# A change to a kernel

A Trainium2 kernel in Tile. Each change is traced through the code before it is run; then its result is given, and at the end why.

## The inputs

From the reference program:

~~~python
D_MODEL = 2048
BATCH = 1
SEQ = 256
DEPTH = 1
BRANCH_WIDTH = 1024
N_BRANCH = 3
GLA_HEADS = 4
GLA_DK = 128
GLA_DV = 256
GLA_RANK = 16
GLA_TAU = 16.0
GLA_CHUNK = 64
SWA_Q_HEADS = 16
SWA_KV_HEADS = 2
SWA_HEAD_DIM = 64
SWA_WINDOW = 128
MOBA_HEADS = 8
MOBA_HEAD_DIM = 128
MOBA_BLOCK = 256
MOBA_TOPK = 3
MOBA_Q_CHUNK = 16
DEEPNORM_ALPHA = (2 * DEPTH) ** 0.25
DEEPNORM_BETA = (8 * DEPTH) ** -0.25
LN_EPS = 1e-5
RMS_EPS = 1e-6
IN_SPLITS = (
    GLA_HEADS * GLA_DK, GLA_HEADS * GLA_DK, GLA_HEADS * GLA_DV, GLA_RANK, BRANCH_WIDTH,
    SWA_Q_HEADS * SWA_HEAD_DIM, SWA_KV_HEADS * SWA_HEAD_DIM, SWA_KV_HEADS * SWA_HEAD_DIM, BRANCH_WIDTH,
    MOBA_HEADS * MOBA_HEAD_DIM, MOBA_HEADS * MOBA_HEAD_DIM, MOBA_HEADS * MOBA_HEAD_DIM, BRANCH_WIDTH,
    N_BRANCH * D_MODEL,
)
VALUE_SEGMENTS = (2, 7, 11)
D_IN = sum(IN_SPLITS)
_first_inputs = first_inputs
_narrow_inputs = first_inputs
MIX_WIDTH = D_MODEL
CONV_CH = MIX_WIDTH // 2
CONV_GROUPS = 8
CHUNK = 64
def setup_inputs(seed=0):
    out = dict(first_inputs(seed))
    for name, value in second_inputs(seed + 1).items():
        if name != "x":
            out[name + "_2"] = value
    for name, value in third_inputs(seed + 2).items():
        if name != "x":
            out[name + "_3"] = value
    return out
def setup_inputs(seed=0):
    import zlib
    import numpy as np
    out = dict(_drawn_inputs(seed))
    spreads = {}
    factors = {'swa_sinks': 3.647, 'b_i_3': 6.288}
    for name, (base, spread) in spreads.items():
        noise = np.random.default_rng([zlib.crc32(name.encode()), seed]).standard_normal(out[name].shape)
        drawn = base * np.exp(spread * noise) if base else spread * noise
        out[name] = __import__('jax').numpy.asarray(drawn.astype(out[name].dtype))
    for name, factor in factors.items():
        out[name] = (out[name] * factor).astype(out[name].dtype)
    return out
~~~

## The kernel

This version passes the check below. Parts that the changes do not touch are left out, as marked.

~~~python
import math
from contextlib import ExitStack
import numpy as np
import concourse.bass as bass
import concourse.tile as tile
from concourse import mybir
F32 = mybir.dt.float32
F32R = mybir.dt.float32r
I32 = mybir.dt.int32
AF = mybir.ActivationFunctionType
ALU = mybir.AluOpType
AX = mybir.AxisListType
D = 2048
T = 256
KT = 16
ALPHA = 2.0 ** 0.25
NEG = -(2.0 ** 100)
LEVELS = (64, 32, 16, 8, 4, 2, 1)
def _units(w):
    K, C = w.shape
    v = w.reshape(K // 256, 2, 128, C // 512, 512).transpose(3, 0, 2, 1, 4)
    return v.reshape(-1, 128, 1024)
def _units_n(w, n):
    K, C = w.shape
    kk = 1024 // n
# ... lines 26 to 32 left out
def _cols(v):
    return np.ascontiguousarray(v.reshape(-1, 128).T)
# ... lines 35 to 38 left out
    return np.take(w, order, axis=axis).reshape(s)
# ... lines 40 to 47 left out
    up = np.where(i[None, :] > i[:, None], 0.0, NEG)
# ... lines 49 to 57 left out
        first = (i % (2 * hs)) < hs
        m.append((seg[:, None] == seg[None, :]) & first[:, None] & ~first[None, :])
    m.append(np.eye(128, dtype=bool))
    return cf, np.concatenate(m, 1).astype(np.int32)
SUPER3 = [[0, 1, 2], [3, 4, 5], [6, 7, 8], [9, 10, 11], [12, 13], [14, 15]]
SUPER2 = [[0, 1, 2], [3, 4, 5], [6, 7, 8], [9, 10]]
# ... lines 64 to 72 left out
def pack(inp):
# ... lines 74 to 106 left out
    for c in range(2):
        s = slice(c * 512, c * 512 + 512)
        u += [_units(cgate[:, s]), _units(cval[:, s])]
    for c in range(2):
        s = slice(c * 512, c * 512 + 512)
# ... lines 112 to 118 stand in the diff
            u += [_units(wgu[:, f * 512:f * 512 + 512]), _units(wgu[:, 5632 + f * 512:5632 + f * 512 + 512])]
        else:
            u.append(_units(wd[SUPER2[f][0] * 512:(SUPER2[f][-1] + 1) * 512]))
# ... lines 122 to 132 left out
    a["ln2_r_2"] = np.concatenate([g["ln2_g_2"], g["ln2_b_2"]], 0)
    w = g["w_in_3"][0]
    sp = np.cumsum([0, 768, 768, 768, 512, 64, 8, 768, 768, 768, 768, 6, 6, 512, 512, 512])
    (qa, ka, va, qi, ki, wi, qm, km, vm, om, im, fm, qc, kc, vc) = [w[:, sp[i]:sp[i + 1]] for i in range(15)]
    u = [_units(qi), _units_n(np.concatenate([ki, ki], 1), 128), _units(np.concatenate([qm, km], 1)),
# ... lines 138 to 144 stand in the diff
            u.append(_units(wu[:, f * 512:f * 512 + 512]))
        else:
            u.append(_units(wd[SUPER3[f][0] * 512:(SUPER3[f][-1] + 1) * 512]))
    a["w3"] = np.concatenate(u, 0)
# ... lines 149 to 156 stand in the diff
    d = i[:, None] - i[None, :]
    a["dist"] = np.concatenate([d, d + 128, d], 1)
    a["ln1_r_3"] = np.concatenate([g["ln1_g_3"], g["ln1_b_3"]], 0)
    a["ln2_r_3"] = np.concatenate([g["ln2_g_3"], g["ln2_b_3"]], 0)
    return a
class Engine:
    def __init__(self, B, key, eng):
        self.B, self.key, self.eng = B, key, eng
# ... lines 165 to 173 left out
class Engines:
    def __init__(self, B, nc):
        self.tensor, self.vector = Engine(B, "P", nc.tensor), Engine(B, "V", nc.vector)
        self.scalar, self.gpsimd = Engine(B, "A", nc.scalar), Engine(B, "G", nc.gpsimd)
        self.sync = nc.sync
class Side:
    def __init__(self, gen, now):
# ... lines 181 to 202 stand in the diff
        self.urgent, self.sides, self.fill = [], [], []
        self.units, self.i_dma, self.i_split, self.i_use = [], 0, 0, 0
        self.live, self.hl, self.used = {}, {}, {}
    def account(self, key, op, a, k):
# ... lines 207 to 209 left out
        psum = any(x.space == bass.MemoryType.PSUM for x in ins + [out])
        if key == "P":
            if op == "matmul":
                rhs = a[2]
                m = rhs.free_size()
                c = max(m, 256) / 2400.0 if rhs.dtype == F32R else max(m, 128) * 4 / 2400.0
                if m == 1:
                    c = 0.11
            else:
# ... lines 219 to 225 stand in the diff
            if fn is not None and fn != self.act_set:
                self.act_set = fn
                c += 1.283
        elif key == "V":
# ... lines 230 to 236 stand in the diff
        end = max(self.clk[key], ready) + c
        self.clk[key] = end
        if self.cur is not None:
            self.cur.ready = end + self.HOP
    def can(self, s):
        e, now = s.next, self.clk["P"]
        if e == "P":
            return s.ready <= now and self.free_bank()
# ... lines 245 to 252 stand in the diff
        self.pick = "V" if s.next in ("V", "F") or (s.next == "*" and self.clk["V"] < self.clk["A"]) else "A"
        self.cur, before = s, self.cur
        try:
            s.next = next(s.gen)
            while isinstance(s.next, Side) and s.next.done:
# ... lines 258 to 263 left out
        self.cur = before
# ... lines 265 to 281 left out
    def tick(self):
        while True:
            moved = False
            for s in self.active():
                self.start(s)
                if not s.done and not s.blocked() and s.next is not None and self.can(s):
                    self.advance(s)
                    moved = True
            self.sweep()
            if not moved:
                return
    def wait(self, *sides):
        while not all(s.done for s in sides):
# ... lines 295 to 311 left out
    def add_urgent(self, gen):
        return self._add(self.urgent, gen)
    def add_fill(self, gen):
        return self._add(self.fill, gen)
    def copy(self, out, in_, scale=None):
        if self.pick == "V":
            if scale is None:
                self.nc.vector.tensor_copy(out, in_)
            else:
                self.nc.vector.tensor_scalar(out, in_, scale, None, op0=ALU.mult)
        elif scale is None:
            self.nc.scalar.copy(out, in_)
        else:
            self.nc.scalar.activation(out, in_, AF.Copy, scale=scale)
# ... lines 326 to 328 left out
    def page(self, shape, dt=F32):
        return self.pp.tile(shape, dt, name=self.name("pg"), tag="pg")
    def scr(self, shape, dt=F32):
        return self.ps.tile(shape, dt, name=self.name("sc"), tag="sc")
    def small(self, shape, dt=F32):
        return self.pq.tile(shape, dt, name=self.name("sm"), tag="sm")
    def const(self, shape, dt=F32, tag=None):
        n = self.name("cst")
        return self.pc.tile(shape, dt, name=n, tag=tag or n)
    def bank(self):
        return self.pm.tile([128, 512], F32, name=self.name("mb"), tag="mb")
# ... lines 340 to 356 stand in the diff
            self.base = self.used.pop(self.i_split - self.HL, 0.0)
            nc.scalar.copy(hi[:, :n], t[:, :n])
            self.base = max(self.base, self.clk["A"])
# ... lines 360 to 369 stand in the diff
        nc = self.nc
        nb = (cols + 255) // 256
        banks = [self.bank() for _ in range(nb)]
        per = 1024 // max(cols, 32) if cols != 32 else nk
        nblk = max(1, cols // 128)
# ... lines 375 to 380 stand in the diff
                for cb in range(nblk):
                    c = kk * cols + cb * 128
                    o = banks[cb // 2][:M, (cb % 2) * 256:(cb % 2) * 256 + 256]
                    for t, (wt, xt) in enumerate(((hi, xh), (hi, xl), (lo, xh))):
                        nc.tensor.matmul(o, wt[:, c:c + M], xt, start=(k == 0 and t == 0 and cb % 2 == 0),
                                         stop=(k == nk - 1 and t == 2), skip_group_check=True)
                    self.tick()
# ... lines 388 to 415 stand in the diff
    def kt_of(pages):
        return lambda k: (pages[k // 4][0][:, k % 4, :], pages[k // 4][1][:, k % 4, :])
# ... lines 418 to 426 stand in the diff
        t = self.small([128, n])
        nc.vector.tensor_scalar(t, v, float(scale), float(eps), op0=ALU.mult, op1=ALU.add)
        nc.gpsimd.tensor_tensor(out, t, self.mhalf.to_broadcast([128, n]), op=ALU.pow)
    def rsqrt_steps(self, out, v, scale, eps):
        nc = self.nc
        n = v.shape[-1]
        t = self.small([128, n])
# ... lines 434 to 494 stand in the diff
        nc = self.nc
        for half in range(2):
            gb = [self.page([128, 1024]) for _ in range(2)]
            for i in range(2):
                nc.sync.dma_start(gb[i], rows[i:i + 1, half * 1024:half * 1024 + 1024].to_broadcast([128, 1024]))
# ... lines 500 to 510 left out
    def plan(self, b):
        w, n = self.ap[f"w{b}"], (self.ap[f"w{b}n"], 512)
        u = [(w[i], 1024) for i in range(w.shape[0])]
        at = {1: 0, 2: 56, 3: 10}[b]
        self.units += u[:at] + [n] + u[at:]
    def load(self, name, shape, dt=F32, src=None, tag=None):
        t = self.const(shape, dt, tag)
        self.nc.sync.dma_start(t, self.ap[name] if src is None else src)
        return t
    def setup(self):
        cf = self.load("cf", list(CF.shape))
        ci = self.load("ci", list(CI.shape), I32)
        self.ident = cf[:, CF_IDENT:CF_IDENT + 128]
# ... lines 524 to 528 left out
        self.ones = cf[:, CF_MISC + 4:CF_MISC + 132]
        self.mean1k = cf[:, CF_MISC + 132:CF_MISC + 260]
# ... lines 531 to 542 stand in the diff
        for tb in range(2):
            for hf in range(2):
                self.nc.scalar.dma_start(h[tb][hf], self.ap["x"][tb, :, hf * 1024:hf * 1024 + 1024])
        return h
    def soft_rows(self, S, bias, sink=None, norm=True, P=None):
# ... lines 548 to 551 left out
        st = self.small([128, 12])
        for tb, q in enumerate((slice(0, 128), slice(128, 384))):
# ... lines 554 to 593 left out
    def attention(self, qT, kT, v0, v1, bias, out):
# ... lines 595 to 597 left out
        P = yield from self.soft_rows(S, bias)
# ... lines 599 to 602 left out
        yield "*"
# ... lines 604 to 616 stand in the diff
        aq, ak = self.page([128, 4, 256]), self.page([128, 4, 256])
        av = [self.page([128, 1024]) for _ in range(2)]
        raw_y = [[self.page([128, 4, 256]) for _ in range(2)] for _ in range(1)]
# ... lines 620 to 638 left out
        def copy_out(dst, scale):
            def ev(b):
                for i in range(2):
                    d = dst[:, 2 * i:2 * i + 2, :]
                    s = b[i].rearrange("p (a t) -> p a t", t=256)
                    if scale is None:
                        nc.scalar.copy(d, s)
                    else:
# ... lines 647 to 656 stand in the diff
            self.gemm_a(x, copy_v(av, c))
        def gla_head(h, out):
# ... lines 659 to 669 left out
            at = self.scr([128, 384])
# ... lines 671 to 789 left out
            def ev(b):
                hi, lo = pages
                s = self.page([128, 4, 256])
                for i in range(2):
                    q = slice(2 * i, 2 * i + 2)
                    nc.scalar.activation(s[:, q, :], b[i].rearrange("p (a t) -> p a t", t=256), AF.Silu)
                for i in range(2):
                    q = slice(2 * i, 2 * i + 2)
                    nc.vector.tensor_tensor(s[:, q, :], s[:, q, :], raw[:, q, :], op=ALU.mult)
                    self.split(hi[:, q, :], lo[:, q, :], s[:, q, :])
            return ev
        for raws, need in ((ya, s_gla), (yb, s_swa), (yc, s_mob)):
            for c in range(2):
                pages = self.split_pages(1)[0]
                e = ev_gate(raws[c], pages)
                def ev(b, e=e, need=need):
                    self.wait(*need)
                    e(b)
# ... lines 808 to 810 left out
        mp = []
        for m in range(4):
            acc = self.page([128, 4, 256])
            pages = self.split_pages(1)[0]
            for n in range(3):
# ... lines 816 to 822 left out
                def ev_u(b, n=n, gate=gate, acc=acc, pages=pages):
                    for i in range(2):
# ... lines 825 to 831 left out
                        if n == 2:
                            self.split(pages[0][:, q, :], pages[1][:, q, :], acc[:, q, :])
# ... lines 834 to 850 stand in the diff
                d = dst[:, 2 * i:2 * i + 2, :]
                s = b[i].rearrange("p (a t) -> p a t", t=256)
                if scale is None:
# ... lines 854 to 864 stand in the diff
        def gen(b):
# ... lines 866 to 874 left out
                        nc.vector.scalar_tensor_tensor(d, p, w, d, op0=ALU.mult, op1=ALU.add)
# ... lines 876 to 896 stand in the diff
        def take(n):
            o[0] += n
            return v2[:, o[0] - n:o[0]]
        cw, gw, cb_, cg, cbb, nw = take(248), take(96), take(8), take(8), take(8), take(1)
        l1g, l1b, l2g, l2b = take(16), take(16), take(16), take(16)
        gs = self.load("gdn_s", [128, 16], src=ap["gdn_s"].to_broadcast([128, 16]), tag="c3")
        ident, tri = self.ident, self.tri
        ch = [self.page([128, 4, 256]) for _ in range(2)]
        ca = [self.page([128, 4, 256]) for _ in range(2)]
        cy = self.split_pages(2)
# ... lines 907 to 1042 left out
        def head(hd, qT, kT, vT, out):
# ... lines 1044 to 1046 left out
            A, B = self.page([128, 4, 256]), self.page([128, 4, 256])
            N, U, WX = A[:, 0], A[:, 1], A[:, 2:4]
# ... lines 1049 to 1168 left out
        zs = [self.page([128, 4, 256]) for _ in range(2)]
        for c in range(2):
            def ev_z(b, c=c):
                for i in range(2):
                    nc.scalar.activation(zs[c][:, 2 * i:2 * i + 2, :], b[i].rearrange("p (a t) -> p a t", t=256), AF.Silu)
            self.gemm_b(x, ev_z)
            if c == 0:
                s_cn = self.add_urgent(conv_norm())
# ... lines 1177 to 1183 stand in the diff
        for c in range(2):
            for i in range(2):
# ... lines 1186 to 1195 stand in the diff
                for i in range(2):
                    nc.scalar.activation(dst[:, 2 * i:2 * i + 2, :], b[i].rearrange("p (a t) -> p a t", t=256), AF.Silu)
            return ev
        def act_up(g_, pages):
            def ev(b):
                for i in range(2):
                    q = slice(2 * i, 2 * i + 2)
                    nc.vector.tensor_tensor(g_[:, q, :], g_[:, q, :], b[i].rearrange("p (a t) -> p a t", t=256), op=ALU.mult)
                    self.split(pages[0][:, q, :], pages[1][:, q, :], g_[:, q, :])
            return ev
        def up(f):
            g_ = self.page([128, 4, 256])
            pages = self.split_pages(1)[0]
# ... lines 1209 to 1218 stand in the diff
                i = [n for n, fs in enumerate(sup) if f in fs][0]
                hid.setdefault(i, []).append(up(f))
            else:
# ... lines 1222 to 1231 stand in the diff
        o = [0]
        def take(n):
# ... lines 1234 to 1240 stand in the diff
        ident = self.ident
        seg = (slice(0, 128), slice(128, 384))
        tbs = (slice(0, 128), slice(128, 256))
        ys = self.split_pages
        y = [None] * 4
        def ykt(k):
# ... lines 1247 to 1265 left out
        def index():
            yield s_nt
            idx = self.const([128, 384])
            for hd in range(8):
                rows = slice((hd % 2) * 64, (hd % 2) * 64 + 64)
# ... lines 1271 to 1364 left out
        vp = [self.page([128, 2, 512]) for _ in range(3)]
        def val(j, tb):
# ... lines 1367 to 1376 stand in the diff
            gen = self.conv4(qkm[c], mw, c * 4)
            self.gemm_b(x, lambda b, gen=gen: s_cv.append(self.add_urgent(gen(b))))
        for c in range(3):
            self.gemm_a(x, copy_vp(c))
# ... lines 1381 to 1429 left out
        def ev_qk(c):
            def ev(b):
                for i in range(2):
                    d, s = qka[c][:, 2 * i:2 * i + 2, :], b[i].rearrange("p (a t) -> p a t", t=256)
                    if c * 4 + 2 * i < 6:
                        nc.scalar.activation(d, s, AF.Copy, scale=128 ** -0.5)
                    else:
                        nc.scalar.copy(d, s)
# ... lines 1438 to 1440 left out
        def out_split(dst, p, scale=None):
# ... lines 1442 to 1451 left out
        def ahead(hd):
# ... lines 1453 to 1459 left out
            bias = w[:, 0:384]
# ... lines 1461 to 1467 left out
            yield from out_split(ykt(hd), O[:, 0:256])
        s_a = [self.add(ahead(i)) for i in range(6)]
# ... lines 1470 to 1479 stand in the diff
            t = self.scr([128, 64])
            for i in range(2):
# ... lines 1482 to 1490 left out
        def chead(hd):
            slope = 2.0 ** (-8.0 * (hd + 1) / 4)
            Ps = []
            for m in range(2):
                rows = slice(m * 64, m * 64 + 64)
# ... lines 1496 to 1498 left out
                if m == 0:
                    yield "V"
                    w = self.page([128, 1024])
                    bias = w[:, 0:384]
# ... lines 1503 to 1525 left out
        def ev_o(c):
            def ev(b):
                self.wait(*s_m)
                for i in range(len(b)):
                    s = self.page([128, 2, 256])
                    nc.scalar.activation(s, b[i].rearrange("p (a t) -> p a t", t=256), AF.Sigmoid)
                    k = c * 4 + 2 * i
                    nc.vector.tensor_tensor(s, s, mr[k // 4][:, k % 4:k % 4 + 2, :], op=ALU.mult)
                    for j in range(2):
                        hi, lo = ykt(6 + k + j)
                        self.split(hi, lo, s[:, j, :])
            return ev
        self.gemm_b(x, ev_o(0))
        self.gemm_b(x, ev_o(1), cols=256)
# ... lines 1540 to 1552 stand in the diff
            pages = self.split_pages(1)[0]
            def ev(b):
                for i in range(2):
                    q = slice(2 * i, 2 * i + 2)
                    p = b[i].rearrange("p (a t) -> p a t", t=256)
                    nc.scalar.activation(g_[:, q, :], p, AF.Relu)
                    nc.vector.scalar_tensor_tensor(g_[:, q, :], p, 0.0, g_[:, q, :], op0=ALU.max, op1=ALU.mult)
# ... lines 1560 to 1607 stand in the diff
    nc = _bacc.Bacc("TRN2", target_bir_lowering=False, num_devices=1)
# ... lines 1609 to 1613 left out
    ap["out"] = nc.dram_tensor("out_0_dram", (2, 128, D), F32, kind="ExternalOutput").ap()
# ... lines 1615 to 1618 stand in the diff
~~~

## The check

Each version is built for the chip and then run in the instruction-level simulator with its race detector on. The run must end, and the outputs must be finite and agree with the reference within bounds. A version can fail by a data race, a semaphore race, a deadlock, NaN or inf, wrong values, a read of memory that it has not written, or a refusal by the build. The simulator fills memory that was never written with NaN and refuses most reads of bytes that still belong to an earlier tile. Tile gives a tile its slot at its first write; tiles of one tag take their slots in the order in which the code first writes them, while other ready work may be reordered; a deadlock over slots is found when the kernel is built.

## Change 1, to the kernel above

~~~diff
--- before.py
+++ after.py
@@ -112,7 +112,7 @@
         u += [_units(qw[:, s]), _units(kw[:, s]), _units(vw[:, s])]
     u.append(_units(zw))
     wo = g["w_out_2"][0]
-    u += [_units(wo[:1024]), _units(wo[1024:])]
+    u += [_units(wo[:1024, :1536]), _units(wo[1024:, :1536]), _units(wo[:, 1536:])]
     wgu, wd = g["w_gate_up_2"][0], g["w_down_2"][0]
     for kind, f in _ffn_order(SUPER2):
         if kind == "up":
@@ -138,7 +138,7 @@
          _units(np.concatenate([va, vm], 1)), _units(np.concatenate([qa, ka], 1)), _units(qc), _units(kc), _units(vc),
          _units(om[:, :512]), _units_n(om[:, 512:], 256)]
     wo = g["w_out_3"][0]
-    u += [_units(wo[:1536]), _units(wo[1536:])]
+    u += [_units(wo[:1536, :1536]), _units(wo[1536:, :1536]), _units(wo[:, 1536:])]
     wu, wd = g["w_up_3"][0], g["w_down_3"][0]
     for kind, f in _ffn_order(SUPER3):
         if kind == "up":
@@ -149,8 +149,7 @@
     a["w3n"] = _narrow(np.concatenate([wi, im, fm], 1))
     a["v3"] = np.concatenate([g["conv_m_3"][0].reshape(4, 12, 128).transpose(2, 1, 0).reshape(128, 48),
                               _cols(g["m_norm_g_3"][0]), _cols(g["c_norm_g_3"][0]),
-                              _cols(g["ln1_g_3"][0]), _cols(g["ln1_b_3"][0]),
-                              _cols(g["ln2_g_3"][0]), _cols(g["ln2_b_3"][0])], 1)
+                              _cols(g["ln1_g_3"][0]), _cols(g["ln1_b_3"][0])], 1)
     a["bif"] = np.concatenate([g["b_i_3"], g["b_f_3"]], 1)
     a["lam"] = np.concatenate([g["lam_q1_3"], g["lam_k1_3"], g["lam_q2_3"], g["lam_k2_3"]], 1)
     i = np.arange(128, dtype=np.float32)
@@ -181,22 +180,33 @@
         self.gen, self.done, self.ready, self.next, self.holds = gen, False, now, None, False
     def blocked(self):
         return isinstance(self.next, Side) and not self.next.done
+class Event(Side):
+    def __init__(self):
+        super().__init__(None, 0.0)
+    def set(self, at):
+        self.done, self.ready = True, at
 FUNC_SET = {AF.Exp: 0, AF.Ln: 1, AF.Sigmoid: 2, AF.Silu: 3, AF.Sqrt: 4}
 class Builder:
     RAW, HL, AHEAD, WINDOW = 5, 4, 3, 4
+    LATE, NEAR = 2, 1
+    ZV, HOLD = 4, 0.5
+    Z0 = ((0, 4), (4, 4), (8, 4), (12, 4))
+    Z1 = ((0, 1), (1, 1), (2, 2), (4, 4), (8, 4), (12, 4))
+    TAIL, PAGES, SCR = 4, 30, 8
+    NSPLIT = (1, 1, 2, 2, 2, 2, 2, 2, 2)
     HOP, LAG, FILL, BANKS = 0.2, 3.0, 0.8, 4
     def __init__(self, ctx, tc, ap):
         self.tc, self.ap = tc, ap
         self.nc = Engines(self, tc.nc)
         self.clk = {"P": 0.0, "V": 0.0, "A": 0.0, "G": 0.0}
         self.cur, self.base, self.act_set, self.pick = None, 0.0, None, None
-        self.n = 0
+        self.n, self.hold = 0, math.inf
         PS = bass.MemoryType.PSUM
         self.praw = ctx.enter_context(tc.tile_pool(name="praw", bufs=self.RAW))
         self.phl = ctx.enter_context(tc.tile_pool(name="phl", bufs=self.HL))
         self.pc = ctx.enter_context(tc.tile_pool(name="pc", bufs=1))
-        self.pp = ctx.enter_context(tc.tile_pool(name="pp", bufs=30))
-        self.ps = ctx.enter_context(tc.tile_pool(name="ps", bufs=8))
+        self.pp = ctx.enter_context(tc.tile_pool(name="pp", bufs=self.PAGES))
+        self.ps = ctx.enter_context(tc.tile_pool(name="ps", bufs=self.SCR))
         self.pq = ctx.enter_context(tc.tile_pool(name="pq", bufs=32))
         self.pm = ctx.enter_context(tc.tile_pool(name="pm", bufs=4, space=PS))
         self.pd = ctx.enter_context(tc.tile_pool(name="pd", bufs=self.BANKS, space=PS))
@@ -219,7 +229,7 @@
                 c = 0.109
             c += 0.002
         elif key == "A":
-            c = (0.05 if psum else 0.093) + 0.000834 * n
+            c = (0.05 if psum else 0.093) + 0.000834 * n + 0.09 * sum(isinstance(k.get(i), bass.AP) for i in ("bias", "scale"))
             if k.get("accum_out") is not None:
                 c += 0.093
             fn = FUNC_SET.get(a[2]) if op == "activation" else None
@@ -230,7 +240,7 @@
             if op in ("bn_stats", "max", "match_replace"):
                 n = max([x.free_size() for x in ins])
             two = op in ("tensor_copy", "tensor_scalar", "memset") and not psum
-            c = 0.066 + 0.001042 * n * (0.5 if two else 1.0)
+            c = 0.066 + 0.001042 * n * (0.5 if two else 1.0) + 0.06 * sum(isinstance(i, bass.AP) and i.free_size() == 1 for i in a[2:4])
         else:
             c = 0.1 + 0.0022 * n + (0.4 if k.get("op") == ALU.pow else 0.0)
         ready = self.cur.ready if self.cur is not None else self.base
@@ -245,8 +255,8 @@
         if e == "F":
             return s.ready <= now and self.clk["V"] <= now + self.FILL
         if e == "*":
-            return s.ready <= now + 0.3 and min(self.clk["A"], self.clk["V"]) <= now + self.LAG
-        return s.ready <= now + 0.3 and self.clk[e] <= now + self.LAG
+            return s.ready <= now + 0.3 and min(self.clk["A"], self.clk["V"]) <= min(now + self.LAG, self.hold)
+        return s.ready <= now + 0.3 and self.clk[e] <= min(now + self.LAG, self.hold)
     def free_bank(self):
         return sum(s.holds for s in self.urgent + self.sides) < self.BANKS
     def advance(self, s):
@@ -340,17 +350,25 @@
     def side_bank(self):
         self.cur.holds = True
         return self.pd.tile([128, 512], F32, name=self.name("sb"), tag="sb")
-    def get(self):
-        nc, u = self.nc, self.i_use
-        self.i_use += 1
-        N = len(self.units)
-        while self.i_dma < min(N, u + self.RAW + self.AHEAD):
+    def prefetch(self, upto):
+        while self.i_dma < upto:
             src, n = self.units[self.i_dma]
             t = self.praw.tile([128, 1024], F32, name=self.name("raw"), tag="raw")
-            nc.sync.dma_start(t[:, :n], src)
+            self.nc.sync.dma_start(t[:, :n], src)
             self.live[self.i_dma] = (t, n)
             self.i_dma += 1
-        while self.i_split < min(N, u + self.AHEAD + 1):
+    def get(self, more=True):
+        u = self.i_use
+        self.i_use += 1
+        if more:
+            self.ahead(u, u + self.AHEAD + 1)
+        hi, lo, at = self.hl.pop(u)
+        self.clk["P"] = max(self.clk["P"], at)
+        return hi, lo, u
+    def ahead(self, u, upto):
+        nc, N = self.nc, len(self.units)
+        self.prefetch(min(N, u + self.RAW + self.AHEAD))
+        while self.i_split < min(N, upto) and not (self.urgent and self.i_split > u + self.NEAR):
             t, n = self.live.pop(self.i_split)
             hi = self.phl.tile([128, 1024], F32R, name=self.name("hi"), tag="hi")
             lo = self.phl.tile([128, 1024], F32R, name=self.name("lo"), tag="lo")
@@ -360,10 +378,7 @@
             nc.vector.tensor_tensor(lo[:, :n], t[:, :n], hi[:, :n], op=ALU.subtract)
             self.hl[self.i_split] = (hi, lo, self.clk["V"] + self.HOP)
             self.i_split += 1
-        hi, lo, at = self.hl.pop(u)
-        self.clk["P"] = max(self.clk["P"], at)
         self.base = 0.0
-        return hi, lo, u
     def done_with(self, u):
         self.used[u] = self.clk["P"]
     def gemm_b(self, x, evict, nk=KT, cols=512, k0=0):
@@ -375,6 +390,7 @@
         M = min(cols, 128)
         k = 0
         while k < nk:
+            x(k0 + k)
             hi, lo, u = self.get()
             for kk in range(per):
                 xh, xl = x(k0 + k)
@@ -388,28 +404,48 @@
                 k += 1
             self.done_with(u)
         self.evict(evict, banks)
-    def evict(self, ev, banks):
+    def evict(self, ev, *banks):
         self.base = self.clk["P"] + self.HOP
-        ev(banks)
+        ev(*banks)
         self.base = 0.0
         self.tick()
-    def gemm_a(self, x, evict, nk=KT, k0=0):
-        nc = self.nc
+    def gemm_a(self, x, evict, nk=KT, k0=0, tail=0):
         banks = [self.bank(), self.bank()]
-        for i in range(nk // 2):
-            hi, lo, u = self.get()
+        n = nk // 2
+        def part(i, hl, kk, tb):
+            k = 2 * i + kk
+            xh, xl = x(k0 + k)
+            w = slice(kk * 512, kk * 512 + 512)
+            ts = slice(tb * 128, tb * 128 + 128)
+            for t, (xt, wt) in enumerate(((xh, hl[0]), (xh, hl[1]), (xl, hl[0]))):
+                self.nc.tensor.matmul(banks[tb], xt[:, ts], wt[:, w], start=(k == 0 and t == 0),
+                                      stop=(k == nk - 1 and t == 2), skip_group_check=True)
+            self.tick()
+        for i in range(n - tail):
+            hl = self.get()
             for kk in range(2):
-                k = 2 * i + kk
-                xh, xl = x(k0 + k)
-                w = slice(kk * 512, kk * 512 + 512)
                 for tb in range(2):
-                    ts = slice(tb * 128, tb * 128 + 128)
-                    for t, (xt, wt) in enumerate(((xh, hi), (xh, lo), (xl, hi))):
-                        nc.tensor.matmul(banks[tb], xt[:, ts], wt[:, w], start=(k == 0 and t == 0),
-                                         stop=(k == nk - 1 and t == 2), skip_group_check=True)
-                    self.tick()
-            self.done_with(u)
-        self.evict(evict, banks)
+                    part(i, hl, kk, tb)
+            self.done_with(hl[2])
+        if tail:
+            u = self.i_use
+            self.ahead(u + tail, u + tail)
+            hls = [self.get(more=False) for i in range(tail)]
+            for tb in range(2):
+                for i in range(tail):
+                    for kk in range(2):
+                        part(n - tail + i, hls[i], kk, tb)
+                    if tb == 1:
+                        self.done_with(hls[i][2])
+                        if i < tail - self.LATE:
+                            self.ahead(hls[i][2] + 1, hls[i][2] + self.HL + 1)
+                if tb == 0:
+                    self.hold = self.clk["P"] + tail * 6 * 0.215 - self.HOLD
+                    self.evict(evict, banks[0], 0)
+            self.hold = math.inf
+        else:
+            self.evict(evict, banks[0], 0)
+        self.evict(evict, banks[1], 1)
     def split_pages(self, n):
         return [(self.page([128, 4, 256], F32R), self.page([128, 4, 256], F32R)) for _ in range(n)]
     @staticmethod
@@ -418,9 +454,41 @@
     def split(self, hi, lo, src):
         self.nc.scalar.copy(hi, src)
         self.nc.vector.tensor_tensor(lo, src, hi, op=ALU.subtract)
-    def ln_stats(self, h, st, c):
-        for tb in range(2):
-            self.nc.vector.bn_stats(st[:, tb, c, :], h[tb][c // 2][:, (c % 2) * 512:(c % 2) * 512 + 512])
+    class Norm:
+        def __init__(self, B, h):
+            self.B, self.h = B, h
+            self.st = B.const([128, 2, 4, 6], tag="st")
+            self.mv, self.rs, self.nm = B.small([128, 2, 2]), B.small([128, 2]), B.small([128, 2])
+            self.mean, self.scale = [Event(), Event()], [Event(), Event()]
+        def load(self, rows):
+            B = self.B
+            self.gb = [[B.page([128, 1024]) for _ in range(2)] for _ in range(2)]
+            for i in range(2):
+                for hf in range(2):
+                    B.nc.sync.dma_start(self.gb[i][hf],
+                                        rows[i:i + 1, hf * 1024:hf * 1024 + 1024].to_broadcast([128, 1024]))
+        def stats(self, c, tb):
+            B, nc = self.B, self.B.nc
+            nc.vector.bn_stats(self.st[:, tb, c, :], self.h[tb][c // 2][:, (c % 2) * 512:(c % 2) * 512 + 512])
+            if c == 3:
+                nc.vector.bn_aggr(self.mv[:, tb, :], self.st[:, tb, :, :])
+                self.mean[tb].set(B.clk["V"])
+                B.base = B.clk["V"]
+                B.rsqrt(self.rs[:, tb:tb + 1], self.mv[:, tb, 1:2], 1.0, 1e-5)
+                self.scale[tb].set(B.clk["G"] + B.HOP)
+        def shift(self, tb):
+            self.B.nc.vector.scalar_tensor_tensor(self.nm[:, tb:tb + 1], self.mv[:, tb, 0:1], -1.0,
+                                                  self.rs[:, tb:tb + 1], op0=ALU.mult, op1=ALU.mult)
+        def apply(self, tb, c0, n):
+            nc = self.B.nc
+            i, s = c0 // 1024, slice(c0 % 1024, c0 % 1024 + n)
+            z, g, b = self.h[tb][i][:, s], self.gb[0][i][:, s], self.gb[1][i][:, s]
+            yield self.mean[tb]
+            yield "V"
+            nc.vector.scalar_tensor_tensor(z, z, self.mv[:, tb, 0:1], g, op0=ALU.subtract, op1=ALU.mult)
+            yield self.scale[tb]
+            yield "V"
+            nc.vector.scalar_tensor_tensor(z, z, self.rs[:, tb:tb + 1], b, op0=ALU.mult, op1=ALU.add)
     def rsqrt(self, out, v, scale, eps):
         nc = self.nc
         n = v.shape[-1]
@@ -434,61 +502,72 @@
         nc.vector.tensor_scalar(t, v, float(scale), float(eps), op0=ALU.mult, op1=ALU.add)
         yield "G"
         nc.gpsimd.tensor_tensor(out, t, self.mhalf.to_broadcast([128, n]), op=ALU.pow)
-    def ln_scale(self, st):
-        nc = self.nc
-        mv = self.small([128, 2, 2])
-        rs = self.small([128, 2])
-        for tb in range(2):
-            nc.vector.bn_aggr(mv[:, tb, :], st[:, tb, :, :])
-        self.rsqrt(rs, mv[:, :, 1], 1.0, 1e-5)
-        nm = self.small([128, 2])
-        nc.vector.scalar_tensor_tensor(nm, mv[:, :, 0], -1.0, rs, op0=ALU.mult, op1=ALU.mult)
-        return mv, rs, nm
-    def ln_split(self, h, st, gcol, bcol):
-        nc = self.nc
-        self.base = self.clk["P"] + self.HOP
-        mv, rs, nm = self.ln_scale(st)
-        self.base = 0.0
+    def ln_split(self, ln, gcol, bcol):
+        nc, h = self.nc, ln.h
         pages = self.split_pages(4)
-        sides = []
-        def half(c, hf, zs):
-            z = [h[tb][c // 2][:, (c % 2) * 512:(c % 2) * 512 + 512] for tb in range(2)]
-            zq = [t[:, hf * 256:hf * 256 + 256] for t in z]
-            yield "V"
-            nc.vector.tensor_scalar(zq[0], zq[0], mv[:, 0, 0:1], rs[:, 0:1], op0=ALU.subtract, op1=ALU.mult)
-            nc.scalar.activation(zq[1], zq[1], AF.Identity, bias=nm[:, 1:2], scale=rs[:, 1:2])
-            hi, lo = pages[c]
-            yield "P"
-            b = self.side_bank()
-            for j in range(2):
+        of, first, sides = [None] * KT, 0, []
+        moved = [Event(), Event()]
+        def shift(tb):
+            yield ln.scale[tb]
+            yield "V"
+            ln.shift(tb)
+            moved[tb].set(self.cur.ready)
+        def scaled(tb, k0, n):
+            z = h[tb][k0 // 8][:, k0 % 8 * 128:(k0 % 8 + n) * 128]
+            if tb and k0 < self.ZV:
+                yield ln.scale[tb]
+                yield "V"
+                nc.vector.tensor_scalar(z, z, ln.mv[:, tb, 0:1], ln.rs[:, tb:tb + 1], op0=ALU.subtract, op1=ALU.mult)
+            else:
+                yield moved[tb]
+                yield "A"
+                nc.scalar.activation(z, z, AF.Identity, bias=ln.nm[:, tb:tb + 1], scale=ln.rs[:, tb:tb + 1])
+        def tiles(k0, n):
+            i = k0 // 8
+            for tb in range(2):
+                for d in {zs[tb][k0 + j] for j in range(n)}:
+                    yield d
+            yield "P"
+            b = self.side_bank()
+            for j in range(n):
                 for tb in range(2):
+                    c = (k0 % 8 + j) * 128
                     nc.tensor.transpose(b[:, j * 256 + tb * 128: j * 256 + tb * 128 + 128],
-                                        zq[tb][:, j * 128:j * 128 + 128], self.ident)
-            yield "A"
-            f = self.page([128, 2, 256])
-            r = self.cur.ready
-            for j in range(2):
-                k = c * 4 + hf * 2 + j
-                p = b[:, j * 256:j * 256 + 256]
-                nc.scalar.activation(hi[:, hf * 2 + j, :], p, AF.Identity, bias=bcol[:, k:k + 1], scale=gcol[:, k:k + 1])
-            r, self.cur.ready = self.cur.ready, r
-            for j in range(2):
-                k = c * 4 + hf * 2 + j
-                p = b[:, j * 256:j * 256 + 256]
-                nc.vector.tensor_scalar(f[:, j, :], p, gcol[:, k:k + 1], bcol[:, k:k + 1], op0=ALU.mult, op1=ALU.add)
-            self.cur.ready = max(r, self.cur.ready)
-            yield "V"
-            q = slice(hf * 2, hf * 2 + 2)
+                                        h[tb][i][:, c:c + 128], self.ident)
+            hi, lo = pages[k0 // 4]
+            f = self.page([128, n, 256])
+            yield "A"
+            for j in range(n):
+                k = k0 + j
+                nc.scalar.activation(hi[:, k % 4, :], b[:, j * 256:j * 256 + 256], AF.Identity, bias=bcol[:, k:k + 1],
+                                     scale=gcol[:, k:k + 1])
+            yield "V"
+            for j in range(n):
+                k = k0 + j
+                nc.vector.tensor_scalar(f[:, j, :], b[:, j * 256:j * 256 + 256], gcol[:, k:k + 1], bcol[:, k:k + 1],
+                                        op0=ALU.mult, op1=ALU.add)
+            q = slice(k0 % 4, k0 % 4 + n)
             nc.vector.tensor_tensor(lo[:, q, :], f, hi[:, q, :], op=ALU.subtract)
-        for c in range(4):
-            for hf in range(2):
-                sides.append(self.add_urgent(half(c, hf, None)))
+        zs = [[None] * KT, [None] * KT]
+        def z(tb, k0, n):
+            zs[tb][k0:k0 + n] = [self.add_urgent(scaled(tb, k0, n))] * n
+        self.add_urgent(shift(0))
+        for k0, n in self.Z0:
+            z(0, k0, n)
+        for m, n in enumerate(self.NSPLIT):
+            for k0, w in self.Z1:
+                if first <= k0 < first + n:
+                    z(1, k0, w)
+            sides.append(self.add_urgent(tiles(first, n)))
+            of[first:first + n] = [sides[-1]] * n
+            first += n
+            if m == 1:
+                self.add_urgent(shift(1))
         at = self.kt_of(pages)
         def x(k):
-            s = sides[k // 2]
-            if not s.done:
-                self.wait(s)
-            self.clk["P"] = max(self.clk["P"], s.ready)
+            if not of[k].done:
+                self.wait(of[k])
+            self.clk["P"] = max(self.clk["P"], of[k].ready)
             return at(k)
         return x, sides
     def ln_residual(self, h, rows, sides):
@@ -531,12 +610,16 @@
         self.lev = [ci[:, l * 128:l * 128 + 128] for l in range(8)]
     def load_x(self):
         pages = self.split_pages(4)
+        f = [self.page([128, 4, 256]) for _ in range(4)]
         for c in range(4):
-            f = self.page([128, 4, 256])
-            self.nc.scalar.dma_start(f, self.ap["x_t"][:, c * 1024:(c + 1) * 1024].rearrange("p (k t) -> p k t", t=256))
+            self.nc.sync.dma_start(f[c], self.ap["x_t"][:, c * 1024:(c + 1) * 1024].rearrange("p (k t) -> p k t", t=256))
+            if c == 0:
+                self.prefetch(1)
+        self.prefetch(3)
+        for c in range(4):
             for q in range(2):
                 s = slice(q * 2, q * 2 + 2)
-                self.split(pages[c][0][:, s, :], pages[c][1][:, s, :], f[:, s, :])
+                self.split(pages[c][0][:, s, :], pages[c][1][:, s, :], f[c][:, s, :])
         return pages
     def load_h(self):
         h = [[self.page([128, 1024]) for _ in range(2)] for _ in range(2)]
@@ -604,13 +687,15 @@
         self.copy(out, O[:, 0:256])
     def block1(self):
         nc, ap = self.nc, self.ap
+        xp = self.load_x()
+        wup = self.load("gla_w", [32, 512], tag="c1")
+        self.setup()
         v1 = self.load("v1", list(ap["v1"].shape), tag="v")
         norm_g, b_merge = v1[:, 0:2], v1[:, 2:50]
         ln_g, ln_b = v1[:, 50:66], v1[:, 66:82]
-        wup = self.load("gla_w", [32, 512], tag="c1")
         glab = self.load("gla_b", [128, 512], src=ap["gla_b"].to_broadcast([128, 512]), tag="c2")
         sink = self.load("sinks", [128, 16], src=ap["sinks"].to_broadcast([128, 16]), tag="c3")
-        xp = self.load_x()
+        self.prefetch(self.RAW)
         x = self.kt_of(xp)
         alrT = self.const([32, 256], tag="c4")
         g = self.page([128, 2, 512])
@@ -647,10 +732,7 @@
                         nc.scalar.activation(d, s, AF.Copy, scale=float(scale))
             return ev
         def copy_v(dst, c):
-            def ev(b):
-                for tb in range(2):
-                    nc.scalar.copy(dst[tb][:, c * 512:c * 512 + 512], b[tb])
-            return ev
+            return lambda b, tb: nc.scalar.copy(dst[tb][:, c * 512:c * 512 + 512], b)
         self.gemm_b(x, copy_out(aq, 128 ** -0.5))
         self.gemm_b(x, copy_out(ak, None))
         for c in range(2):
@@ -834,17 +916,12 @@
                 self.gemm_b(y, ev_u, nk=8, k0=n * 8)
             mp.append(pages)
         h = self.load_h()
-        st = self.stats()
-        def ev_o(c):
-            def ev(b):
-                for tb in range(2):
-                    s = h[tb][c // 2][:, (c % 2) * 512:(c % 2) * 512 + 512]
-                    nc.vector.scalar_tensor_tensor(s, s, ALPHA, b[tb], op0=ALU.mult, op1=ALU.add)
-                self.ln_stats(h, st, c)
-            return ev
+        ln = self.Norm(self, h)
         for c in range(4):
-            self.gemm_a(self.kt_of(mp), ev_o(c))
-        return h, st, ln_g, ln_b, ap["ln_r"]
+            if c == 3:
+                x, sides = self.ln_split(ln, ln_g, ln_b)
+            self.gemm_a(self.kt_of(mp), self.ev_h(h, c, True, ln), tail=self.last(c))
+        return h, x, self.add_fill(self.ln_residual(h, ap["ln_r"], sides))
     def copy_out(self, dst, scale):
         def ev(b):
             for i in range(2):
@@ -854,11 +931,6 @@
                     self.nc.scalar.copy(d, s)
                 else:
                     self.nc.scalar.activation(d, s, AF.Copy, scale=float(scale))
-        return ev
-    def copy_v(self, dst, c):
-        def ev(b):
-            for tb in range(2):
-                self.nc.scalar.copy(dst[tb][:, c * 512:c * 512 + 512], b[tb])
         return ev
     def conv4(self, dst, wcol, c0):
         nc = self.nc
@@ -876,21 +948,20 @@
             yield "A"
             nc.scalar.activation(dst, dst, AF.Silu)
         return gen
-    def ev_h(self, h, c, first, st=None):
+    def ev_h(self, h, c, first, ln=None):
         nc = self.nc
-        def ev(b):
-            for tb in range(2):
-                s = h[tb][c // 2][:, (c % 2) * 512:(c % 2) * 512 + 512]
-                if first:
-                    nc.vector.scalar_tensor_tensor(s, s, ALPHA, b[tb], op0=ALU.mult, op1=ALU.add)
-                else:
-                    nc.vector.tensor_tensor(s, s, b[tb], op=ALU.add)
-            if st is not None:
-                self.ln_stats(h, st, c)
+        def ev(b, tb):
+            s = h[tb][c // 2][:, (c % 2) * 512:(c % 2) * 512 + 512]
+            if first:
+                nc.vector.scalar_tensor_tensor(s, s, ALPHA, b, op0=ALU.mult, op1=ALU.add)
+            else:
+                nc.vector.tensor_tensor(s, s, b, op=ALU.add)
+            if ln is not None:
+                ln.stats(c, tb)
         return ev
-    def stats(self):
-        return self.const([128, 2, 4, 6], tag="st")
-    def block2(self, h, x, res):
+    def last(self, c):
+        return self.TAIL if c == 3 else 0
+    def block2(self, h, x, res, store):
         nc, ap = self.nc, self.ap
         v2 = self.load("v2", list(ap["v2"].shape), tag="w")
         o = [0]
@@ -1177,7 +1248,7 @@
         self.wait(*s_conv, s_cn)
         if res is not None:
             self.wait(res)
-        for c in range(4):
+        for c in range(3):
             self.gemm_a(self.kt_of(cy), self.ev_h(h, c, True), nk=8)
         self.wait(*s_head)
         gy = self.split_pages(2)
@@ -1186,10 +1257,11 @@
                 q = slice(2 * i, 2 * i + 2)
                 nc.vector.tensor_tensor(zs[c][:, q, :], zs[c][:, q, :], yr[c][:, q, :], op=ALU.mult)
                 self.split(gy[c][0][:, q, :], gy[c][1][:, q, :], zs[c][:, q, :])
-        st = self.stats()
-        for c in range(4):
-            self.gemm_a(self.kt_of(gy), self.ev_h(h, c, False, st), nk=8)
-        x2, sides = self.ln_split(h, st, l1g, l1b)
+        ln = self.Norm(self, h)
+        for c in range(3):
+            self.gemm_a(self.kt_of(gy), self.ev_h(h, c, False, ln), nk=8)
+        x2, sides = self.ln_split(ln, l1g, l1b)
+        self.gemm_a(self.kt_of(cy + gy), self.ev_h(h, 3, True, ln), tail=self.TAIL)
         res = self.add_fill(self.ln_residual(h, ap["ln1_r_2"], sides))
         def act_gate(dst):
             def ev(b):
@@ -1209,10 +1281,15 @@
             self.gemm_b(x2, act_gate(g_))
             self.gemm_b(x2, act_up(g_, pages))
             return pages
-        st = self.ffn(SUPER2, up, h, res)
-        return h, st, l2g, l2b, ap["ln2_r_2"]
-    def ffn(self, sup, up, h, res):
-        st = self.stats()
+        def end(ln):
+            if store:
+                ln.load(ap["ln2_r_2"])
+                return None, self.store(ln)
+            return self.ln_split(ln, l2g, l2b)
+        x3, sides = self.ffn(SUPER2, up, h, res, end)
+        return h, x3, sides if store else self.add_fill(self.ln_residual(h, ap["ln2_r_2"], sides))
+    def ffn(self, sup, up, h, res, end):
+        ln = self.Norm(self, h)
         hid = {}
         for kind, f in _ffn_order(sup):
             if kind == "up":
@@ -1222,10 +1299,13 @@
                 if f == 0 and res is not None:
                     self.wait(res)
                 pages = hid.pop(f)
+                last = f == len(sup) - 1
                 for c in range(4):
-                    last = f == len(sup) - 1
-                    self.gemm_a(self.kt_of(pages), self.ev_h(h, c, f == 0, st if last else None), nk=4 * len(pages))
-        return st
+                    if last and c == 3:
+                        x = end(ln)
+                    self.gemm_a(self.kt_of(pages), self.ev_h(h, c, f == 0, ln if last else None), nk=4 * len(pages),
+                                tail=self.last(c) if last else 0)
+        return x
     def block3(self, h, x, res):
         nc, ap = self.nc, self.ap
         v3 = self.load("v3", list(ap["v3"].shape), tag="v")
@@ -1234,7 +1314,7 @@
             o[0] += n
             return v3[:, o[0] - n:o[0]]
         mw, mg, cgn = take(48), take(6), take(4)
-        l1g, l1b, l2g, l2b = take(16), take(16), take(16), take(16)
+        l1g, l1b = take(16), take(16)
         bif = self.load("bif", [128, 12], src=ap["bif"].to_broadcast([128, 12]), tag="c3")
         lamv = self.load("lam", [128, 256], src=ap["lam"].to_broadcast([128, 256]), tag="c1")
         dist = self.load("dist", [128, 384], tag="c2")
@@ -1367,10 +1447,7 @@
             c = j * 128
             return vp[c // 512][:, tb, c % 512:c % 512 + 128]
         def copy_vp(c):
-            def ev(b):
-                for tb in range(2):
-                    nc.scalar.copy(vp[c][:, tb, :], b[tb])
-            return ev
+            return lambda b, tb: nc.scalar.copy(vp[c][:, tb, :], b)
         qkm = [self.page([128, 4, 256]) for _ in range(3)]
         s_cv = []
         for c in range(3):
@@ -1470,10 +1547,7 @@
         qc, kc, vc = self.page([128, 4, 256]), self.page([128, 4, 256]), self.page([128, 2, 512])
         self.gemm_b(x, self.copy_out(qc, 64 ** -0.5))
         self.gemm_b(x, self.copy_out(kc, None))
-        def ev_vc(b):
-            for tb in range(2):
-                nc.scalar.copy(vc[:, tb, :], b[tb])
-        self.gemm_a(x, ev_vc)
+        self.gemm_a(x, lambda b, tb: nc.scalar.copy(vc[:, tb, :], b))
         lt = self.const([128, 4])
         def lam():
             yield "V"
@@ -1540,13 +1614,14 @@
         self.wait(*s_a)
         if res is not None:
             self.wait(res)
-        for c in range(4):
+        for c in range(3):
             self.gemm_a(ykt, self.ev_h(h, c, True), nk=12)
         self.wait(*s_c)
-        st = self.stats()
-        for c in range(4):
-            self.gemm_a(ykt, self.ev_h(h, c, False, st), nk=4, k0=12)
-        x2, sides = self.ln_split(h, st, l1g, l1b)
+        ln = self.Norm(self, h)
+        for c in range(3):
+            self.gemm_a(ykt, self.ev_h(h, c, False, ln), nk=4, k0=12)
+        x2, sides = self.ln_split(ln, l1g, l1b)
+        self.gemm_a(ykt, self.ev_h(h, 3, True, ln), tail=self.TAIL)
         res = self.add_fill(self.ln_residual(h, ap["ln1_r_3"], sides))
         def up(f):
             g_ = self.page([128, 4, 256])
@@ -1560,48 +1635,32 @@
                     self.split(pages[0][:, q, :], pages[1][:, q, :], g_[:, q, :])
             self.gemm_b(x2, ev)
             return pages
-        st = self.ffn(SUPER3, up, h, res)
-        return h, st, l2g, l2b, ap["ln2_r_3"]
-    def store(self, h, st, rows):
-        nc = self.nc
-        mv, rs, nm = self.ln_scale(st)
-        for half in range(2):
-            gb = [self.page([128, 1024]) for _ in range(2)]
-            for i in range(2):
-                nc.sync.dma_start(gb[i], rows[i:i + 1, half * 1024:half * 1024 + 1024].to_broadcast([128, 1024]))
-            for q in range(2):
-                s = slice(q * 512, q * 512 + 512)
-                for tb in range(2):
-                    z = h[tb][half][:, s]
-                    if tb:
-                        nc.scalar.activation(z, z, AF.Identity, bias=nm[:, 1:2], scale=rs[:, 1:2])
-                    else:
-                        nc.vector.tensor_scalar(z, z, mv[:, 0, 0:1], rs[:, 0:1], op0=ALU.subtract, op1=ALU.mult)
-                    nc.vector.tensor_tensor(z, z, gb[0][:, s], op=ALU.mult)
-                    nc.vector.tensor_tensor(z, z, gb[1][:, s], op=ALU.add)
-                    c = half * 1024 + q * 512
-                    nc.sync.dma_start(self.ap["out"][tb, :, c:c + 512], z)
+        def end(ln):
+            ln.load(ap["ln2_r_3"])
+            return self.store(ln)
+        return None, None, self.ffn(SUPER3, up, h, res, end)
+    def store(self, ln):
+        def part(tb, c):
+            yield from ln.apply(tb, c * 512, 512)
+            self.nc.sync.dma_start(self.ap["out"][tb, :, c * 512:c * 512 + 512],
+                                   ln.h[tb][c // 2][:, (c % 2) * 512:(c % 2) * 512 + 512])
+        return [self.add_urgent(part(tb, c)) for tb in range(2) for c in range(4)]
 def build(tc, ap, blocks=(1, 2, 3)):
     with ExitStack() as ctx:
         B = Builder(ctx, tc, ap)
         ctx.enter_context(tc.manual_schedule())
-        B.setup()
-        state = None
         for b in blocks:
             B.plan(b)
-        for b in blocks:
-            if b == 1:
-                state = B.block1()
-            else:
-                if state is None:
-                    h, xp, res = B.load_h(), B.kt_of(B.load_x()), None
-                else:
-                    h, st, g, bb, rows = state
-                    xp, sides = B.ln_split(h, st, g, bb)
-                    res = B.add_fill(B.ln_residual(h, rows, sides))
-                state = (B.block2 if b == 2 else B.block3)(h, xp, res)
-        B.store(state[0], state[1], state[4])
-_OUTS = [((2, 128, D), "float32")]
+        if blocks[0] == 1:
+            h, x, res = B.block1()
+        else:
+            B.setup()
+            h, x, res = B.load_h(), B.kt_of(B.load_x()), None
+        if 2 in blocks:
+            h, x, res = B.block2(h, x, res, blocks[-1] == 2)
+        if 3 in blocks:
+            h, x, res = B.block3(h, x, res)
+        B.wait(*res)
 def kernel(**inputs):
     import concourse.bacc as _bacc
     from concourse.bass_utils import run_bass_kernel_spmd as _run
@@ -1615,4 +1674,4 @@
     with tile.TileContext(nc) as tc:
         build(tc, ap)
     r = _run(nc, [arrays], core_ids=[0])
-    return r.results[0]["out_0_dram"].reshape(1, T, D)
+    return np.asarray(r.results[0]["out_0_dram"]).reshape(1, T, D)
~~~

### Trace

1. Hunks in order.
- `pack`: output weights of blocks 2 and 3 are re-cut into columns 0..1535 by row group, then columns 1536..2047 whole; `v3` loses 32 columns.
- `Event`, new constants, pools `pp` 30 and `ps` 8 as before; cost terms; `hold` in `can`.
- `get` is split into `prefetch`, `get`, `ahead` (tags `raw`, `hi`, `lo`); `gemm_b` calls `x` before `get`.
- `gemm_a` gains `tail` and evicts each bank separately.
- `Norm` replaces `ln_stats`/`ln_scale`; `ln_split` is rewritten; `load_x` uses the sync queue.
- Block 1 loads are reordered; `copy_v`, `ev_h`, `copy_vp`, the `vc` copy take `(b, tb)`.
- Blocks 2 and 3 take three columns in two parts and column 3 whole; `ffn` takes `end`; `store` becomes sides; `build` and the return are rewritten.

2. Do weights match consumption? Block 2: `wo[:1024, :1536]` gives 3 columns of 4 units, read by three `nk=8` calls over `cy`; `wo[1024:, :1536]` gives 3 of 4, read over `gy`; `wo[:, 1536:]` gives 8 units, read by `kt_of(cy + gy)` with `nk=16`. Block 3: 3 columns of 6 units (`nk=12`), 3 of 2 (`nk=4, k0=12`), then 8. All agree, and the narrow positions 56 and 10 precede these units.

3. `v3`: 48 + 6 + 4 + 16 + 16 = 90 columns; `take` asks for `mw, mg, cgn, l1g, l1b`, 90. The final store takes its rows from `ln2_r_3`. Closed.

4. `gemm_a` without tail: `part` visits kk, then tb, the old order; `start` holds once per bank at k = 0, t = 0. By the Trainium skill's PSUM page the first matmul of a group clears its bank's bits; the two groups have separate banks, so neither clears the other. The callback is now called as `ev(b, tb)` with one bank; the printed callers all take that form. `gemm_b` still passes one list through `*banks`.

5. Tail of 4, n = 8, unit u first of the tail. Head trips are i = 0..3. `ahead(u + 4, u + 4)` splits through u+3, and its guard `i_split > u + 5` cannot stop it. `hi` has 4 slots for u..u+3; u-1 was released by its matmuls. The four `get(more=False)` calls find their keys. At tb 0 bank 0 gets units u..u+3, its `stop` falls at k = 15, and the eviction follows. At tb 1 `done_with` is followed by `ahead` for i = 0, 1. In `ffn` the last super has two members: `nk=8`, n = 4, so no head trip; `start` is in the tail, once per bank. Correct.

6. Can `hl.pop(u)` miss a key? With urgent sides pending, `get` at u still splits u and u+1, since the guard needs `i_split > u + 1`. `live.pop` needs a load, and `prefetch` reaches u+7 first. Closed.

7. Raw slots. `ahead(u + 4, ...)` loads to index u+11 while splits reach u+3; `raw` has 5 slots, so u+9..u+11 wait for splits of u+4..u+6, written later. Does that cycle? The first `get` loads indices 5..7 before splits 0..2 too, and the splits need only loaded units and `hi`/`lo` slots freed by the tail matmuls. Those splits never read what lies behind on the sync queue.

8. One neighbour there: the residual's `gb` loads share that sync queue and the `pg` tag with `f` in `tiles`. If `gb` is issued while u+9..u+11 wait, and a later `f` had to queue behind `gb` for its slot, splits behind `f` on VectorE could be held. Whether `gb` is traced that early depends on `active`, `start` and `_add`, whose lines are left out. Demand on the 30 page slots is modest (step 11), so scarcity does not force it. This remains a possible deadlock, not a shown one.

9. `Norm`: `st[:, tb, c, :]` is written for c = 0..3 before `bn_aggr` at c = 3, because only the final pass of each column passes `ln`. In blocks 2 and 3 columns 0..2 pass it in the second part and column 3 in the whole call. `mv`, `rs`, `nm` are each written for a tb before their own event of that tb (`mean`, `scale`, `moved`) fires. `rsqrt` runs with n = 1 on SBUF operands, legal on GpSimd. `shift` gives minus mean times scale.

10. `ln_split`: `NSPLIT` sums to 16. `Z0` covers tb 0. For tb 1, first = 0, 1, 2, 4, 8, 12 each register their `Z1` widths; first = 6, 10, 14 reuse earlier entries. So `zs` has no `None` when `tiles` runs for its range. Scale pieces stay inside 1024 columns: k0 = 12 gives 512..1023. The transposes wait on both tb sides, and `x` waits on `of[k]` before reading pages. `hi` uses gain and bias, `f` the same, `lo` is their difference. The sides exist before the statistics, but they yield on events, so no value is read early. `x` of the new norm is first called after the tail finishes, so no wait asks for an event still to come.

11. Pages in block 2's tail: h 4, `cy` 4, `gy` 4, new pages 8, a few `f`, residual 2: about 24 of 30, and the new pages are written only after the tail's second half. Block 1 has `mp` 8, h 4, new 8: similar.

12. Store: `(z - mean) * g`, then `* rs + b`, the same norm reassociated. `gb` is loaded in `ln.load` before the sides; each output DMA follows its own apply. `B.wait(*res)` receives the list from block 3, while block 2 returns a fill side since `blocks[-1]` is 3.

13. Early `load_x`: it needs only `split` and pages, no constant from `setup`; four `f` plus eight pages fit. `mhalf` and `ident` are first used later.

14. Weighing: weights, events and statistics line up, and every printed read has an earlier writer. The riskiest access is the raw load run past its splits in the tail; `while self.i_split < min(N, upto)` in the next `get` frees those slots without needing the sync queue. The coupling through `gb` stays a possibility on unseen lines. A pass is forecast, with deadlock as the main alternative.

Verdict before the run: it passes the check (chance of passing: 69 in 100).

### Result

The version deadlocked.

~~~text
DeadlockException: Deadlock detected!
Tile raw1354_10419 (needed by I-10420, InstDMACopy from kernel.py::357) is waiting for a slot of tag 'raw' of pool 'praw' (bufs=5); all of that tag's slots are held by raw1345_10365, raw1346_10379, raw1349_10397, raw1352_10415, raw1353_10417.
If the tiles on a line above must be live at the same time, raise bufs= for their tag or give some of them another tag.
  line 1674, in kernel: with tile.TileContext(nc) as tc:
~~~

## Trying a fix

Tile `raw1354` finds all five slots of `raw` held, by `raw1345` to `raw1353`. With u the tail's first unit, the name gaps fit u+4 to u+8 held and u+9 waiting for u+4's split. `ahead(u + tail, u + tail)` traces loads through u+11, yet splits only through u+3. The tail's later `ahead` calls stop at `not (self.urgent and self.i_split > u + self.NEAR)` while normalization sides are pending. So u+4 is split in the next `get`, after `x(k0 + k)` has waited for those of the sides that it needs. Likely a residual `gb` load sits behind u+9 on the sync queue, holding later `pg` writes: step 8's possibility. Loads must not outrun splits by more than `RAW`, unless nothing needed by those splits stands behind the loads. Bounding the prefetch also covers the same overrun in ordinary guarded `get` calls.

~~~diff
--- before.py
+++ after.py
@@ -368,5 +368,5 @@
     def ahead(self, u, upto):
         nc, N = self.nc, len(self.units)
-        self.prefetch(min(N, u + self.RAW + self.AHEAD))
+        self.prefetch(min(N, self.i_split + self.RAW))
         while self.i_split < min(N, upto) and not (self.urgent and self.i_split > u + self.NEAR):
             t, n = self.live.pop(self.i_split)
~~~

Each load now reuses a slot whose split is already traced, so the sync queue never waits for a later split. Five units stand loaded from `i_split` at entry, and one `ahead` call splits at most four, so `live.pop` finds its key; an unguarded `get` loads as far as before. No tile is added. The remaining risk is a second fault on unseen lines, in page slots or the rewritten norm, which this deadlock hid. A pass is likelier. Chance of passing: 74 in 100.

The patched version passed the check.

The run, not on a chip, confirms that bounding loads by splits cures the deadlock; it does not single out `gb`, a guess at left-out lines. That the next `get` comes after `x(k0 + k)` holds where `gemm_b` is next, as in the printed `up` of blocks 2 and 3; the call that follows block 1's tail is left out. "an unguarded `get` loads as far as before" is false: the first `get` stops at index 4, formerly 7. The patch gives up that load lead; the tail and guarded splits stay.

## Why change 1 failed

A load that reuses a slot should be written after the split that frees it, unless nothing needed by that split stands behind the load. Before the change, each `get` loaded to u+7 and split to u+3 in the same call, without a guard. Only u+4 to u+7 stayed unsplit, four tiles against `RAW` = 5. That fixed distance protected the loads; the guard and the tail removed it.

On a chip. The build stops while the instructions are being ordered, so no program exists and nothing reaches a chip.

The trace in hindsight. Step 7 went wrong. It counted correctly that u+9..u+11 "wait for splits of u+4..u+6, written later", then took it that "the splits need only loaded units and `hi`/`lo` slots freed by the tail matmuls" and closed with "Those splits never read what lies behind on the sync queue", without following what those splits and their neighbours depend on. Its comparison, that the first `get` "loads indices 5..7 before splits 0..2 too", missed the difference: there the splits followed in the same call, unless urgent sides were already pending.

Step 6 quoted the guard and checked only that `hl.pop(u)` and `live.pop` find their keys; it did not count the loaded but unsplit tiles, which can be six there, u+2 to u+7. Step 8 came near with a queue coupling but left it as a possibility. Its reason, that "scarcity does not force it", does not clear the coupling: tiles of one tag are first written in code order, so an `f` written after `gb` would wait for it even with free slots. Step 14 rested on the next `get` freeing the slots "without needing the sync queue", which no printed line shows. Comparing `u + self.RAW + self.AHEAD` with the guard's `u + self.NEAR` against `RAW` would have shown the excess of a guarded `get`; in the tail, with u its first unit, `upto` alone leaves eight unsplit, u+4 to u+11. The patched version ties the load to `self.i_split` instead.

To carry over. When a change lets the consumers of a prefetched tag stop early, or its loads run further ahead, recount the tiles loaded but not yet consumed at the end of the call against the tag's `bufs`, with the new limit and not the old one.
